# Softmax-attention stage: issuing the reciprocal-row-sum store from the scalar engine and rescheduling the scale load on the sync queue

A Trainium2 kernel in raw Bass, reviewed for correctness before it was run.

## The reference

~~~python
import math
import jax, jax.numpy as jnp
from jax import lax
import numpy as np
D_MODEL = 1024
BATCH = 1
SEQ = 2048
DEPTH = 1
EPS = 1e-6
GLA_HEADS = 4
GLA_DK = 48
GLA_DV = 96
GLA_QK_WIDTH = GLA_HEADS * GLA_DK
GLA_WIDTH = GLA_HEADS * GLA_DV
GLA_RANK = 16
GLA_GATE_NORM = 16.0
GLA_CHUNK = 64
FOX_HEADS = 6
FOX_DH = 64
FOX_WIDTH = FOX_HEADS * FOX_DH
FOX_BLOCK = 128
MEM_LEN = 256
MEM_HEADS = 4
MEM_DH = 64
MEM_WIDTH = MEM_HEADS * MEM_DH
MIX_WIDTH = GLA_WIDTH + FOX_WIDTH + MEM_WIDTH
IN_SPLITS = (GLA_QK_WIDTH, GLA_QK_WIDTH, GLA_WIDTH, GLA_RANK, GLA_WIDTH,
             FOX_WIDTH, FOX_WIDTH, FOX_WIDTH, FOX_HEADS, FOX_WIDTH,
             MEM_WIDTH, MEM_WIDTH)
IN_COLS = sum(IN_SPLITS)
kernel_name = "hymba_gla_fox_memory_block"
def rmsnorm(x, g):
    xf = x.astype(jnp.float32)
    y = xf * lax.rsqrt(jnp.mean(xf * xf, axis=-1, keepdims=True) + EPS)
    return (y * g.astype(jnp.float32)).astype(x.dtype)
def gla_chunked(q, k, v, log_a):
    B, T, H, K = q.shape
    V = v.shape[-1]
    C = GLA_CHUNK
    N = T // C
    f32 = jnp.float32
    def chunks(a):
        return a.astype(f32).reshape(B, N, C, H, -1).transpose(1, 0, 3, 2, 4)
    qc = chunks(q) * (K ** -0.5)
    kc, vc, gc = chunks(k), chunks(v), chunks(log_a)
    b = jnp.cumsum(gc, axis=3)
    b_last = b[:, :, :, -1:, :]
    q_dec = qc * jnp.exp(b)
    k_dec = kc * jnp.exp(-b)
    k_to_end = kc * jnp.exp(b_last - b)
    causal = jnp.tril(jnp.ones((C, C), f32))
    attn = jnp.einsum('nbhck,nbhsk->nbhcs', q_dec, k_dec) * causal
    o_intra = jnp.einsum('nbhcs,nbhsv->nbhcv', attn, vc)
    kv_chunk = jnp.einsum('nbhsk,nbhsv->nbhkv', k_to_end, vc)
    decay_chunk = jnp.exp(b_last[:, :, :, 0, :])
    def step(S, inp):
        kv_n, dec_n = inp
        return dec_n[..., None] * S + kv_n, S
    _, S_prev = lax.scan(step, jnp.zeros((B, H, K, V), f32), (kv_chunk, decay_chunk))
    o_inter = jnp.einsum('nbhck,nbhkv->nbhcv', q_dec, S_prev)
    o = (o_intra + o_inter).transpose(1, 0, 3, 2, 4).reshape(B, T, H, V)
    return o
def fox_attention(q, k, v, log_f):
    B, T, H, D = q.shape
    nb = T // FOX_BLOCK
    scale = D ** -0.5
    c = jnp.cumsum(log_f.astype(jnp.float32), axis=1).transpose(0, 2, 1)
    kh = k.transpose(0, 2, 1, 3)
    vh = v.transpose(0, 2, 1, 3)
    q_blocks = q.transpose(0, 2, 1, 3).reshape(B, H, nb, FOX_BLOCK, D).transpose(2, 0, 1, 3, 4)
    c_blocks = c.reshape(B, H, nb, FOX_BLOCK).transpose(2, 0, 1, 3)
    starts = jnp.arange(nb, dtype=jnp.int32) * FOX_BLOCK
    key_pos = jnp.arange(T, dtype=jnp.int32)
    def one_block(args):
        qb, cb, start = args
        s = jnp.einsum('bhqd,bhkd->bhqk', qb, kh).astype(jnp.float32) * scale
        s = s + cb[..., :, None] - c[..., None, :]
        q_pos = start + jnp.arange(FOX_BLOCK, dtype=jnp.int32)
        mask = key_pos[None, :] <= q_pos[:, None]
        p = jax.nn.softmax(jnp.where(mask, s, -jnp.inf), axis=-1)
        return jnp.einsum('bhqk,bhkd->bhqd', p.astype(vh.dtype), vh)
    out = lax.map(one_block, (q_blocks, c_blocks, starts))
    return out.transpose(1, 0, 3, 2, 4).reshape(B, T, H * D)
def memory_attention(q, mk, mv):
    B, T, H, D = q.shape
    s = jnp.einsum('bthd,bmhd->bhtm', q, mk).astype(jnp.float32) * (D ** -0.5)
    p = jax.nn.softmax(s, axis=-1)
    o = jnp.einsum('bhtm,bmhd->bthd', p.astype(mv.dtype), mv)
    return o.reshape(B, T, H * D)
def hybrid_layer(x, mem, norm_g, w_in, w_alpha_up, b_alpha, b_forget, gla_norm_g,
                 mem_norm_g, w_mem_kv, w_out):
    B, T, _ = x.shape
    h = rmsnorm(x, norm_g)
    proj = h @ w_in
    idx = [int(i) for i in np.cumsum(IN_SPLITS)[:-1]]
    (g_q, g_k, g_v, g_lr, g_gate, f_q, f_k, f_v, f_fg, f_gate,
     m_q, m_gate) = jnp.split(proj, idx, axis=-1)
    z_alpha = g_lr @ w_alpha_up + b_alpha
    log_a = jax.nn.log_sigmoid(z_alpha.astype(jnp.float32)) / GLA_GATE_NORM
    o_gla = gla_chunked(g_q.reshape(B, T, GLA_HEADS, GLA_DK),
                        g_k.reshape(B, T, GLA_HEADS, GLA_DK),
                        g_v.reshape(B, T, GLA_HEADS, GLA_DV),
                        log_a.reshape(B, T, GLA_HEADS, GLA_DK))
    o_gla = rmsnorm(o_gla, gla_norm_g).reshape(B, T, GLA_WIDTH).astype(x.dtype)
    o_gla = o_gla * jax.nn.silu(g_gate)
    log_f = jax.nn.log_sigmoid((f_fg + b_forget).astype(jnp.float32))
    o_fox = fox_attention(f_q.reshape(B, T, FOX_HEADS, FOX_DH),
                          f_k.reshape(B, T, FOX_HEADS, FOX_DH),
                          f_v.reshape(B, T, FOX_HEADS, FOX_DH), log_f)
    o_fox = o_fox.astype(x.dtype) * jax.nn.silu(f_gate)
    mkv = rmsnorm(mem, mem_norm_g) @ w_mem_kv
    M = mem.shape[1]
    mk, mv = jnp.split(mkv, 2, axis=-1)
    o_mem = memory_attention(m_q.reshape(B, T, MEM_HEADS, MEM_DH),
                             mk.reshape(B, M, MEM_HEADS, MEM_DH),
                             mv.reshape(B, M, MEM_HEADS, MEM_DH))
    o_mem = o_mem.astype(x.dtype) * jax.nn.silu(m_gate)
    mixed = jnp.concatenate([o_gla, o_fox, o_mem], axis=-1)
    return x + mixed @ w_out
def setup_inputs(seed: int = 0) -> dict:
    key = jax.random.key(seed)
    ks = jax.random.split(key, 14)
    f32 = jnp.float32
    nrm = lambda k, s: jax.random.normal(k, s, f32)
    return {
        "x": nrm(ks[0], (BATCH, SEQ, D_MODEL)),
        "mem": nrm(ks[1], (BATCH, MEM_LEN, D_MODEL)),
        "norm_g": 1.0 + 0.02 * nrm(ks[2], (DEPTH, D_MODEL)),
        "w_in": nrm(ks[3], (DEPTH, D_MODEL, IN_COLS)) * D_MODEL ** -0.5,
        "w_alpha_up": nrm(ks[4], (DEPTH, GLA_RANK, GLA_QK_WIDTH)) * GLA_RANK ** -0.5,
        "b_alpha": 0.1 * nrm(ks[5], (DEPTH, GLA_QK_WIDTH)),
        "b_forget": 2.0 + 0.5 * nrm(ks[6], (DEPTH, FOX_HEADS)),
        "gla_norm_g": 1.0 + 0.02 * nrm(ks[7], (DEPTH, GLA_DV)),
        "mem_norm_g": 1.0 + 0.02 * nrm(ks[8], (DEPTH, D_MODEL)),
        "w_mem_kv": nrm(ks[9], (DEPTH, D_MODEL, 2 * MEM_WIDTH)) * D_MODEL ** -0.5,
        "w_out": nrm(ks[10], (DEPTH, MIX_WIDTH, D_MODEL)) * MIX_WIDTH ** -0.5,
        "final_norm_g": 1.0 + 0.02 * nrm(ks[11], (D_MODEL,)),
    }
def reference(x, mem, norm_g, w_in, w_alpha_up, b_alpha, b_forget, gla_norm_g,
              mem_norm_g, w_mem_kv, w_out, final_norm_g):
    h = x
    for layer in range(DEPTH):
        h = hybrid_layer(h, mem, norm_g[layer], w_in[layer], w_alpha_up[layer],
                         b_alpha[layer], b_forget[layer], gla_norm_g[layer],
                         mem_norm_g[layer], w_mem_kv[layer], w_out[layer])
    return rmsnorm(h, final_norm_g)
_drawn_inputs = setup_inputs
def setup_inputs(seed=0):
    import zlib
    import numpy as np
    out = dict(_drawn_inputs(seed))
    spreads = {}
    factors = {'norm_g': 3.728,
     'b_alpha': 3.483,
     'gla_norm_g': 8.0,
     'mem_norm_g': 8.0,
     'final_norm_g': 2.829}
    for name, (base, spread) in spreads.items():
        noise = np.random.default_rng([zlib.crc32(name.encode()), seed]).standard_normal(out[name].shape)
        drawn = base * np.exp(spread * noise) if base else spread * noise
        out[name] = __import__('jax').numpy.asarray(drawn.astype(out[name].dtype))
    for name, factor in factors.items():
        out[name] = (out[name] * factor).astype(out[name].dtype)
    return out
~~~

## The kernel before

This version passed the check below.

Parts that the change does not touch are left out, as marked.

~~~python
import concourse.bass as bass
from concourse import mybir
from contextlib import ExitStack
F32 = mybir.dt.float32
F32R = mybir.dt.float32r
BF16 = mybir.dt.bfloat16
ALU = mybir.AluOpType
ACT = mybir.ActivationFunctionType
AX = mybir.AxisListType
P = 128
D = 1024
T = 2048
M = 256
KT = D // P
TT = T // P
EPS = 1e-6
CH = 512
NCH = T // CH
GLA_H, GLA_DK, GLA_DV, GLA_R, GLA_C, GLA_GATE = 4, 48, 96, 16, 64, 16.0
FOX_H, DH = 6, 64
MEM_H = 4
MIX_T = 8
TOK_C = FOX_H * DH + FOX_H + GLA_R
FGLR = FOX_H + GLA_R
NSPLIT, NGATE, NRAW = 8, 8, 6
NCOL = NSPLIT + NGATE + NRAW
IN = [192, 192, 384, 16, 384, 384, 384, 384, 6, 384, 256, 256]
OFF = [sum(IN[:i]) for i in range(len(IN) + 1)]
G_Q, G_K, G_V, G_LR, G_GATE, F_Q, F_K, F_V, F_FG, F_GATE, M_Q, M_GATE = OFF[:-1]
HI, LO = 0, 1
PASSES = [(HI, HI), (HI, LO), (LO, HI)]
class Scratch:
    def __init__(self, nc):
        def dram(name, shape, dt):
            return nc.dram_tensor(name, shape, dt).ap()
# ... lines 36 to 46 left out
class Pools:
# ... lines 48 to 55 left out
    def sb(self, name, shape, dt=F32, side="left"):
        return self.ctx.enter_context(self.nc.sbuf_tensor(f"{self.tag}_{name}", shape, dt, side=side))
    def ps(self, name, shape, dt=F32):
        return self.ctx.enter_context(self.nc.psum_tensor(f"{self.tag}_{name}", shape, dt))
    def sem(self, name):
        if self.cleared is None:
            return self.ctx.enter_context(self.nc.semaphore(f"{self.tag}_{name}"))
        sem = self.nc.alloc_semaphore(f"{self.tag}_{name}")
        self.cleared.append(sem)
        return sem
class Constants:
    MADE = 9
# ... lines 68 to 91 left out
def memory_keys_values(nc, scr, consts, tokens, mem, mem_norm_g, w_mem_kv):
    ident = consts.ident
    MT = M // P
    KV = 2 * MEM_H * DH
    QUARTERS = 4
    QK = KT // QUARTERS
# ... lines 98 to 241 left out
class TokenStage:
    RAW = 4
# ... lines 244 to 322 left out
def project_tokens(nc, scr, tk, hT, fglr, w_cols):
    V = FOX_H * DH
# ... lines 325 to 437 left out
class ColumnUnits:
    KINDS = ["raw"] * NRAW + ["gate"] * 3 + ["split"] * NSPLIT + ["gate"] * (NGATE - 3)
    FIRST_SPLIT = NRAW + 3
    UNITS = NCOL * NCH
    G0 = 36
    STEPS = T // P
# ... lines 444 to 456 left out
def columns_and_linear_attention(nc, scr, ident, gla_mask, tk, hT, fglr, w_cols, b_forget, w_alpha_up, b_alpha,
                                 gla_norm_g):
    CU = ColumnUnits
    R = 8
    NS = CU.STEPS
    HB = 64
    KR = HB + GLA_DK
    W2 = 2 * GLA_DV
    GV = GLA_H * GLA_DV
    RING = 4
    PAIRS = 2
    QKW = GLA_H * GLA_DK
    Z_UNITS = {10 + 2 * g: g for g in range(NCH)}
    LR_UNIT, CLEAR_UNIT = 7, 24
    gs = 1.0 / GLA_GATE
    ctx = ExitStack()
    with ctx:
# ... lines 474 to 504 left out
        S = [[k.sb(f"S{r}{p}", [KR, W2]) for p in range(PAIRS)] for r in range(RING)]
# ... lines 506 to 528 left out
        IN_DMAS = 16 * 5
        CLEARS = 4 + 1 + RING * PAIRS
        raw = scr.raw.rearrange("(j p) t -> j p t", p=P)
        with nc.Block() as block:
            @block.sync
            def _(sp):
# ... lines 535 to 568 left out
                def store_unit(u):
# ... lines 570 to 576 left out
                    else:
                        for i in (HI, LO):
                            sp.dma_start(scr.split[j - CU.FIRST_SPLIT, i, :, cols], stage[s][i][:, :]).then_inc(stored[s], 16)
                sp.wait_ge(pads, 2 * PAIRS)
                for p in range(PAIRS):
# ... lines 582 to 594 left out
                for u in range(CU.UNITS):
# ... lines 596 to 610 left out
                    n, half_step = CU.step_at(u)
                    if n is not None:
                        if half_step == 0:
                            if n + 2 < NS:
# ... lines 615 to 627 left out
            def _(pe):
                def decay_logits(g):
# ... lines 630 to 634 left out
                    for p in range(PAIRS):
                        nc.tensor.matmul(kvps[p][0:KR, :], wup[p][:, :], lr[:, g * CH:(g + 1) * CH], start=True, stop=True
                                         ).then_inc(z_done, 1)
                def key_side(n):
# ... lines 639 to 647 left out
                    for p in range(PAIRS):
                        mm = nc.tensor.matmul(aps[:, p * 2 * P:(p + 1) * 2 * P], kd[:, p, :],
                                              qpad[:, p, :, :].rearrange("r e t -> r (e t)"), start=True, stop=True)
                    mm.then_inc(attn_done, 1)
                def value_side(n):
# ... lines 653 to 658 left out
                def outputs(n):
# ... lines 660 to 662 left out
                    for p in range(PAIRS):
                        o = ops[:, p * W2:(p + 1) * W2]
                        for e in range(2):
# ... lines 666 to 668 left out
                            nc.tensor.matmul(o[GLA_C * e:GLA_C * (e + 1), :],
                                             qd[n % 2][:, p, GLA_C * e:GLA_C * (e + 1)], S[m % RING][p][:, :],
                                             start=True, stop=False, skip_group_check=True)
                        for e in range(2):
                            h = 2 * p + e
                            mm = nc.tensor.matmul(o[:, e * GLA_DV:(e + 1) * GLA_DV], am[:, h * P:(h + 1) * P],
                                                  vt[:, h * GLA_DV:(h + 1) * GLA_DV],
                                                  start=False, stop=True, skip_group_check=True)
                    mm.then_inc(o_done, 1)
                def chunk_states(n):
# ... lines 679 to 682 left out
                    for p in range(PAIRS):
                        for e in range(2):
                            rows = slice(GLA_C * e, GLA_C * (e + 1))
                            mm = nc.tensor.matmul(kvps[e][0:KR, p * W2:(p + 1) * W2], kt[rows, p * KR:(p + 1) * KR],
                                                  vt[rows, p * W2:(p + 1) * W2], start=True, stop=True)
                    mm.then_inc(kv_done, 1)
                def transposed_outputs(n):
# ... lines 690 to 700 left out
                for u in range(CU.UNITS):
# ... lines 702 to 704 left out
                    n, half_step = CU.step_at(u)
                    if n is not None:
                        if half_step == 0:
                            if n >= 1:
# ... lines 709 to 728 left out
            def _(act):
# ... lines 730 to 768 left out
                def evacuate(u):
                    j, c = divmod(u, NCH)
                    s = u % 2
                    if CU.KINDS[j] == "split":
                        act.wait_ge(projected, u + 1)
                        act.wait_ge(stored[s], CU.sent_before(u))
                        nc.scalar.activation(stage[s][HI][:, :].bitcast(F32R), cps[s][:, :], ACT.Copy).then_inc(hi_done, 1)
                    elif CU.KINDS[j] == "gate":
                        act.wait_ge(projected, u + 1)
                        act.wait_ge(stored[s], CU.sent_before(u))
# ... lines 779 to 789 left out
                for u in range(CU.UNITS):
                    if u in Z_UNITS:
                        softplus(Z_UNITS[u])
                    n, half_step = CU.step_at(u)
                    if n is not None:
                        if half_step == 0:
                            if 0 <= n < NS:
                                copy_values(n)
                                copy_keys(n)
                            if n >= 1:
                                squares(n - 1)
                        elif 0 <= n + 1 < NS:
                            exponentials(n + 1)
                    evacuate(u)
            @block.vector
            def _(dve):
# ... lines 806 to 887 left out
                def evacuate(u):
                    j, c = divmod(u, NCH)
                    s = u % 2
                    if CU.KINDS[j] == "split":
                        dve.wait_ge(hi_done, u - NCH * CU.FIRST_SPLIT + 1)
                        if c == 0:
                            dve.wait_ge(evacuated, u)
                        nc.vector.tensor_tensor(stage[s][LO][:, :].bitcast(F32R), cps[s][:, :], stage[s][HI][:, :],
                                                ALU.subtract).then_inc(evacuated, 1)
                    elif CU.KINDS[j] == "raw":
                        dve.wait_ge(projected, u + 1)
                        if u >= 2:
                            dve.wait_ge(stored[s], CU.sent_before(u))
                        nc.vector.tensor_copy(stage[s][HI][:, :], cps[s][:, :]).then_inc(evacuated, 1)
                def forget_sums():
# ... lines 903 to 906 left out
                    dve.wait_ge(dve_rows, 3)
                    nc.vector.tensor_tensor_scan(f, f, a, 0.0, ALU.add, ALU.max).then_inc(dve_rows, 1)
                dve.wait_ge(rows_copied, 1)
                dve.wait_ge(bias_loaded, 16)
                nc.vector.tensor_scalar(f, f, bf[:, 0:1], None, ALU.add).then_inc(dve_rows, 1)
                for u in range(CU.UNITS):
# ... lines 913 to 916 left out
                    n, half_step = CU.step_at(u)
                    if n is not None:
                        if half_step == 0:
                            if 0 <= n < NS:
# ... lines 921 to 934 left out
            def _(pool):
                def split(j):
                    s = j % 2
                    pool.wait_ge(cols_loaded[s], 16 * (j // 2 + 1))
# ... lines 939 to 1007 left out
                def split_mix(n):
# ... lines 1009 to 1014 left out
                    nc.gpsimd.tensor_tensor(mst[n % 2][LO][:, :, :], mx[:, :, :], mst[n % 2][HI][:, :, :].bitcast(F32),
                                            ALU.subtract).then_inc(mix_lo, 1)
                split(0)
                pool.dma_start(bf[:, :], b_forget.rearrange("a h -> h a")).then_inc(bias_loaded, 16)
                split(1)
                for p in range(PAIRS):
                    pool.memset(wup[p][:, :], 0.0).then_inc(pads, 1)
# ... lines 1022 to 1025 left out
                for u in range(CU.UNITS):
                    j, c = divmod(u, NCH)
                    if c == 0 and j >= 1 and j + 1 < NCOL:
                        split(j + 1)
                    if u == CLEAR_UNIT:
                        clear_tiles()
                    n, half_step = CU.step_at(u)
                    if n is not None:
                        if half_step == 0:
                            if n >= 1:
# ... lines 1036 to 1043 left out
class Ring:
    def __init__(self, it, per):
        self.it, self.per = it, per
    def at(self, n):
        return self.it * self.per + n
class FirstHead:
    def __init__(self, nc, ctx, scr, fox, e=0):
        self.scr, self.fox, self.e = scr, fox, e
        k = Pools(nc, ctx, f"{'fox' if fox else 'att'}{e}")
        W = T if fox else M
# ... lines 1054 to 1056 left out
        self.v = k.sb("v", [P, W // P, 2 * DH], F32R)
        self.zeroed, self.filled = k.sem("zeroed"), k.sem("filled")
        self.pieces = 1 if e else NCH
        self.loaded = [k.sem(f"loaded{g}") for g in range(self.pieces)]
    FILLS = property(lambda self: 2 if self.fox else 1)
    def loads_of(self, g):
# ... lines 1063 to 1079 left out
    def load_v(self, sp, r, g):
        head, v, scr = bass.ds(2 * r + self.e, 1), self.v, self.scr
        if self.fox:
            n = TT // self.pieces
            blocks = slice(n * g, n * (g + 1))
            self.send(sp, g, v[:, blocks, :], scr.fox_v[head, :, blocks, :].rearrange("a p b c -> (a p) b c"))
        elif g == 0:
            self.send(sp, g, v[:, :, :], scr.mem_v[head].rearrange("a p b c -> (a p) b c"))
    def load_qk(self, sp, r, g):
# ... lines 1089 to 1094 left out
        def part(tile, i):
            return scr.split[bass.ds(tile, 1), i, rows, cols].rearrange("a p t -> (a p) t")
        loads = [(qa[top, cols], part(qt, HI)), (qa[bottom, cols], part(qt, LO))]
        if fox:
            head = bass.ds(2 * r + e, 1)
            loads += [(ka[top, cols], part(r + 5, LO)), (ka[bottom, cols], part(r + 5, HI)),
                      (qb[top, cols], part(qt, HI)), (kb[top, cols], part(r + 5, HI)),
                      (qb[DH + 2:DH + 4, cols], scr.crow[0:2, head, cols].rearrange("i a t -> (i a) t")),
                      (kb[DH:DH + 2, cols], scr.crow[2:4, head, cols].rearrange("i a t -> (i a) t"))]
        elif g == 0:
            def key(i):
                return scr.mem_k[bass.ds(r, 1), i, rows, :].rearrange("a p t -> (a p) t")
# ... lines 1107 to 1109 left out
def softmax_attention(nc, scr, ident, ident_b, mask, first, opening, next_stages):
    fox = first.fox
    tag = "fox" if fox else "att"
    W = T if fox else M
    NB = W // P
    NG = T // CH
    ROUNDS = (FOX_H if fox else MEM_H) // 2
    SCALE = DH ** -0.5
    QT = CH // P
    PT = 4
    DEPTH = PT - 1 if fox else PT - 3
    AUX = DH
# ... lines 1122 to 1127 left out
                yield hd, g, i, 0, W
    def key_units(hd, g):
        for j in range(4 * (g + 1) if fox else NB):
            yield hd, g, j, max(0, j - 4 * g) if fox else 0
    turns = [(0, g) for g in range(NG)] + [(1, g) for g in reversed(range(NG))]
    keys_of = lambda g: CH * (g + 1) if fox else W
    ctx = ExitStack()
    with ctx:
        k = Pools(nc, ctx, tag)
        second = FirstHead(nc, ctx, scr, fox, e=1)
        heads = (first, second)
        qa, qb, ka, kb, v = ([getter(x) for x in heads] for getter in (
            lambda x: x.qa, lambda x: x.qb, lambda x: x.ka, lambda x: x.kb, lambda x: x.v))
        prob = [k.sb(f"prob{b}", [P, QT, W]) for b in range(2)]
        pT = [[k.sb(f"pT{b}{i}", [P, CH], F32R) for i in (HI, LO)] for b in range(PT)]
        nmax = [k.sb(f"nmax{b}", [P, CH // P, 4]) for b in range(2)]
        nm = [k.sb(f"nm{b}", [P, CH // P]) for b in range(2)]
        rsum = [k.sb(f"rsum{b}", [P, CH // P]) for b in range(2)]
        rinv = [k.sb(f"rinv{b}", [P, CH // P]) for b in range(2)]
        gate = [k.sb(f"gate{b}", [DH, CH]) for b in range(2)]
        low = [k.sb(f"low{b}", [DH, CH]) for b in range(2)]
        scale = [k.sb(f"scale{b}", [DH, CH]) for b in range(2)]
        o = [k.sb(f"o{b}", [DH, CH]) for b in range(2)]
        om = [[k.sb(f"om{b}{i}", [DH, CH], F32R) for i in (HI, LO)] for b in range(2)]
        sps = [k.ps(f"sps{b}", [P, CH]) for b in range(2)]
        TPS = 4
        tps = [k.ps(f"tps{b}", [P, CH]) for b in range(TPS)]
        ops = [k.ps(f"ops{b}", [P, CH]) for b in range(2)]
        names = ("pool_goes gate_scaled gate_loaded0 gate_loaded1 scored negated maxed expd transposed pt_hi pt_lo "
                 "weighed inverted inv_stored copied added scale_loaded0 scale_loaded1 gated o_hi o_lo stored0 stored1 "
                 "sp_goes").split()
        (pool_goes, gate_scaled, gate_loaded0, gate_loaded1, scored, negated, maxed, expd, transposed, pt_hi, pt_lo,
         weighed, inverted, inv_stored, copied, added, scale_loaded0, scale_loaded1, gated, o_hi, o_lo, stored0,
         stored1, sp_goes) = map(k.sem, names)
        gate_loaded, stored, scale_loaded = (gate_loaded0, gate_loaded1), (stored0, stored1), (scale_loaded0, scale_loaded1)
        n_scores = sum(len(list(score_units(*t))) for t in turns)
        n_keys = sum(len(list(key_units(*t))) for t in turns)
        n_turns = len(turns)
        def at_turn(t):
            return (sum(len(list(score_units(*x))) for x in turns[:t]),
                    sum(len(list(key_units(*x))) for x in turns[:t]))
        def plan(t, last):
            units = list(key_units(*turns[t]))
            ahead = [] if last and t + 1 == n_turns else list(score_units(*turns[(t + 1) % n_turns]))
            done, tiles, out = 0, 0, []
            for m in range(len(units)):
                upto = min(len(ahead), -(-len(ahead) * (m + 1) * (4 if fox else 3) // (3 * len(units))))
                ready = (done if fox and m + 1 < len(units) else upto) * QT // len(ahead) if ahead else 0
                out.append((units[m], list(range(done, upto)), list(range(tiles, ready))))
                done, tiles = upto, ready
            return ahead, out
        def ends(t, m):
            return t >= 1 and m == (3 if fox else 1)
        def rounds(eng, round_):
            with eng.Fori(0, ROUNDS - 1) as r:
                round_(r, False)
            round_(ROUNDS - 1, True)
        with nc.Block() as block:
            @block.sync
            def _(sp):
                def load_gate(r, t):
                    e, g = turns[t]
                    src = scr.gates[bass.ds(r + (3 if fox else 6), 1), DH * e:DH * (e + 1), g * CH:(g + 1) * CH]
                    sp.dma_start(gate[t % 2][:, :], src.rearrange("a p t -> (a p) t")).then_inc(gate_loaded[t % 2], 16)
                for head in opening[:1]:
                    head.first_loads(sp)
                load_gate(0, 0)
                load_gate(0, 1)
                second.first_loads(sp)
                for head in opening[1:]:
                    head.first_loads(sp)
                for stage in next_stages:
                    stage.first_loads(sp)
                def store_inverses(r, t):
                    b = t % 2
                    sp.wait_ge(inverted, r * n_turns + t + 1)
                    sp.wait_ge(gate_scaled, r * n_turns + max(t - 1, 0))
                    sp.sem_inc(sp_goes, 1)
                    sp.dma_start(scr.inv[b].rearrange("(i p) -> p i", p=P), rinv[b][:, :],
                                 allow_slow_non_contiguous=True).then_inc(inv_stored, 16)
                def load_scale(r, t):
                    b = t % 2
                    sp.wait_ge(inv_stored, 16 * (r * n_turns + t + 1))
                    sp.sem_inc(sp_goes, 1)
                    sp.dma_start(scale[b][:, :], scr.inv[b].partition_broadcast(DH)).then_inc(scale_loaded[b], 16)
                def round_(r, last):
                    for t, (e, g) in enumerate(turns):
                        if t + 1 < n_turns:
                            store_inverses(r, t + 1)
                        elif not last:
                            store_inverses(r + 1, 0)
                        sp.wait_ge(o_lo, r * n_turns + t + 1)
                        sp.sem_inc(sp_goes, 1)
                        for i in (HI, LO):
                            dst = scr.mix[i, 4 * g:4 * g + 4, DH * e:DH * (e + 1), bass.ds(r + (3 if fox else 6), 1), :]
                            sp.dma_start(dst.rearrange("a p b t -> p a (b t)"),
                                         om[t % 2][i][:, :].rearrange("p (a t) -> p a t", t=P).bitcast(F32)
                                         ).then_inc(stored[t % 2], 16)
                        if t + 1 < n_turns:
                            load_scale(r, t + 1)
                        elif not last:
                            load_scale(r + 1, 0)
                        if t + 2 < n_turns:
                            load_gate(r, t + 2)
                        elif not last:
                            load_gate(r + 1, t + 2 - n_turns)
                        if not last and t + 2 in (n_turns // 2, n_turns):
                            sp.wait_ge(scored, r * n_scores + at_turn(t + 2)[0])
                            sp.sem_inc(sp_goes, 1)
                            for piece in range(heads[e].pieces):
                                heads[e].load_qk(sp, r + 1, piece)
                        if not last and t + 1 in (n_turns // 2, n_turns):
                            for piece in range(heads[e].pieces):
                                heads[e].load_v(sp, r + 1, piece)
                store_inverses(0, 0)
                load_scale(0, 0)
                rounds(sp, round_)
                for b in range(2):
                    sp.wait_ge(stored[b], 16 * ROUNDS * n_turns)
            @block.tensor
            def _(pe):
                def round_(r, last, prologue=False):
                    S, K, G, E = Ring(r, n_scores), Ring(r, n_keys), Ring(r, n_turns), Ring(r, QT * n_turns)
                    def scores(u, n):
                        e, g, i, c, w = u
                        if i == 0 and c == 0 and e == 0:
                            pe.wait_ge(first.loaded[g], (r + 1 + n // n_scores) * 16 * first.loads_of(g))
                        if n == n_scores // 2:
                            pe.wait_ge(second.loaded[0], (r + 1) * 16 * second.loads_of(0))
                        if n >= 2:
                            pe.wait_ge(negated, S.at(n - 1))
                        qcols = slice((4 * g + i) * P, (4 * g + i + 1) * P)
                        wide = max(w, 2 * P)
                        kcols = slice(c * CH, c * CH + wide)
                        diagonal = fox and c == g
                        nc.tensor.matmul(sps[n % 2][:, 0:wide], qa[e][:, qcols], ka[e][:, kcols],
                                         start=True, stop=False)
                        if diagonal:
                            nc.tensor.matmul(sps[n % 2][:, w - P:w], ident_b[:, :], mask[:, :],
                                             start=False, stop=False, skip_group_check=True)
                        mm = nc.tensor.matmul(sps[n % 2][:, 0:wide], qb[e][:, qcols], kb[e][:, kcols],
                                              start=False, stop=True)
                        mm.then_inc(scored, 1)
                    def transposes(u, n, t, q0):
                        e, g, j, i0 = u
                        pe.wait_ge(pt_lo, K.at(max(n - TPS + 1, 0)))
                        for i in range(i0, QT):
                            if q0:
                                pe.wait_ge(expd, E.at(QT * t + i + 1))
                            mm = nc.tensor.transpose(tps[n % TPS][:, i * P:(i + 1) * P],
                                                     prob[t % 2][:, i, j * P:(j + 1) * P], ident[:, :])
                        mm.then_inc(transposed, 1)
                    def weigh(u, n, t, first, last):
                        e, g, j, i0 = u
                        if first:
                            pe.wait_ge(copied, 2 * G.at(max(t - 1, 0)))
                        for i in (HI, LO):
                            if i == HI:
                                pe.wait_ge(pt_hi, K.at(n + 1))
                            else:
                                pe.wait_ge(pt_lo, K.at(n + 1))
                            mm = nc.tensor.matmul(ops[t % 2][:, i0 * P:CH], v[e][:, j, :], pT[n % PT][i][:, i0 * P:CH],
                                                  start=(first and i == HI), stop=(last and i == LO),
                                                  skip_group_check=True)
                        mm.then_inc(weighed, 1)
                    if prologue:
# ... lines 1294 to 1296 left out
                    waiting = []
                    for t in range(n_turns):
                        k0, s1 = at_turn(t)[1], at_turn(t + 1)[0]
                        ahead, steps = plan(t, last)
                        for m, (u, made, _) in enumerate(steps):
                            transposes(u, k0 + m, t, m == 0)
                            for a in made:
                                scores(ahead[a], s1 + a)
                            waiting.append((u, k0 + m, t, m == 0, m == len(steps) - 1))
                            if len(waiting) > DEPTH:
                                weigh(*waiting.pop(0))
                    for x in waiting:
                        weigh(*x)
                round_(0, False, prologue=True)
                rounds(pe, round_)
            @block.scalar
            def _(act):
                def round_(r, last, prologue=False):
                    K, G, E = Ring(r, n_keys), Ring(r, n_turns), Ring(r, QT * n_turns)
                    def exponentials(t, i):
                        w = keys_of(turns[t % n_turns][1]) - (CH - P * (i + 1) if fox else 0)
                        act.wait_ge(maxed, E.at(QT * t + i + 1))
                        nc.scalar.activation(prob[t % 2][:, i, 0:w], prob[t % 2][:, i, 0:w], ACT.Exp,
                                             bias=nm[t % 2][:, i:i + 1], scale=-1.0,
                                             accum_out=rsum[t % 2][:, i:i + 1]).then_inc(expd, 1)
                    def pt_high(u, n):
                        e, g, j, i0 = u
                        act.wait_ge(transposed, K.at(n + 1))
                        act.wait_ge(weighed, K.at(max(n - PT + 1, 0)))
                        nc.scalar.activation(pT[n % PT][HI][:, i0 * P:CH], tps[n % TPS][:, i0 * P:CH], ACT.Copy
                                             ).then_inc(pt_hi, 1)
                    def copy_out(t):
                        act.wait_ge(weighed, K.at(at_turn(t + 1)[1]))
                        act.wait_ge(o_lo, G.at(max(t - 1, 0)))
                        nc.scalar.activation(o[t % 2][:, :], ops[t % 2][0:DH, :], ACT.Copy).then_inc(copied, 1)
                        nc.scalar.activation(low[t % 2][:, :], ops[t % 2][DH:P, :], ACT.Copy).then_inc(copied, 1)
                    if prologue:
                        for i in range(QT):
                            exponentials(0, i)
                        return
                    for t in range(n_turns):
                        k0 = at_turn(t)[1]
                        for m, (u, _, tiles) in enumerate(plan(t, last)[1]):
                            pt_high(u, k0 + m)
                            for i in tiles:
                                exponentials(t + 1, i)
                            if ends(t, m):
                                copy_out(t - 1)
                    copy_out(n_turns - 1)
                round_(0, False, prologue=True)
                rounds(act, round_)
            @block.vector
            def _(dve):
                def round_(r, last, prologue=False):
                    S, K, G, E = Ring(r, n_scores), Ring(r, n_keys), Ring(r, n_turns), Ring(r, QT * n_turns)
                    def negate(u, n, t):
                        e, g, i, c, w = u
                        dve.wait_ge(scored, S.at(n + 1))
                        if t >= 1 and i == 0 and c == 0:
                            dve.wait_ge(transposed, K.at(at_turn(t - 1)[1]))
                        nc.vector.tensor_scalar(prob[t % 2][:, i, c * CH:c * CH + w], sps[n % 2][:, 0:w], -SCALE, None,
                                                ALU.mult, ALU.min, accum_out=nmax[t % 2][:, i, c:c + 1]
                                                ).then_inc(negated, 1)
                        if c == (g if fox else 0):
                            dve.wait_ge(negated, S.at(n + 1))
                            nc.vector.tensor_reduce(nm[t % 2][:, i:i + 1], nmax[t % 2][:, i, 0:c + 1], AX.X, ALU.min
                                                    ).then_inc(maxed, 1)
                    def pt_low(u, n):
                        e, g, j, i0 = u
                        dve.wait_ge(pt_hi, K.at(n + 1))
                        nc.vector.tensor_tensor(pT[n % PT][LO][:, i0 * P:CH], tps[n % TPS][:, i0 * P:CH],
                                                pT[n % PT][HI][:, i0 * P:CH].bitcast(F32), ALU.subtract
                                                ).then_inc(pt_lo, 1)
                    def invert(t):
                        dve.wait_ge(expd, E.at(QT * (t + 1)))
                        dve.wait_ge(inv_stored, 16 * G.at(max(t - 1, 0)))
                        nc.vector.reciprocal(rinv[t % 2][:, :], rsum[t % 2][:, :]).then_inc(inverted, 1)
                    if prologue:
                        for n, u in enumerate(score_units(*turns[0])):
                            negate(u, n, 0)
                        return
                    for t in range(n_turns):
                        k0, s1 = at_turn(t)[1], at_turn(t + 1)[0]
                        ahead, steps = plan(t, last)
                        invert(t)
                        for m, (u, made, _) in enumerate(steps):
# ... lines 1383 to 1385 left out
                for head in opening:
                    head.first_fill(nc.vector)
                round_(0, False, prologue=True)
                rounds(dve, round_)
            @block.gpsimd
            def _(pool):
                second.first_fill(pool)
                pool.wait_ge(second.filled, second.FILLS)
                def round_(r, last):
                    G = Ring(r, n_turns)
                    def gated_output(t):
                        b = t % 2
                        pool.wait_ge(gate_loaded[b], 16 * (r * (n_turns // 2) + t // 2 + 1))
                        pool.wait_ge(scale_loaded[b], 16 * (r * (n_turns // 2) + t // 2 + 1))
                        nc.gpsimd.tensor_tensor(gate[b][:, :], scale[b][:, :], gate[b][:, :], ALU.mult
                                                ).then_inc(gate_scaled, 1)
                        pool.wait_ge(copied, 2 * G.at(t + 1))
                        nc.gpsimd.tensor_tensor(o[b][:, :], o[b][:, :], low[b][:, :], ALU.add).then_inc(added, 1)
                        pool.wait_ge(gate_scaled, G.at(t + 1))
                        pool.wait_ge(added, G.at(t + 1))
                        nc.gpsimd.tensor_tensor(o[b][:, :], o[b][:, :], gate[b][:, :], ALU.mult).then_inc(gated, 1)
                        pool.wait_ge(gated, G.at(t + 1))
                        pool.wait_ge(stored[b], 32 * (r * (n_turns // 2) + t // 2))
                        pool.sem_inc(pool_goes, 1)
                        nc.gpsimd.tensor_scalar(om[b][HI][:, :], o[b][:, :], 1.0, 1.0, ALU.mult, ALU.mult).then_inc(o_hi, 1)
                        pool.wait_ge(o_hi, G.at(t + 1))
                        nc.gpsimd.tensor_tensor(om[b][LO][:, :], o[b][:, :], om[b][HI][:, :].bitcast(F32),
                                                ALU.subtract).then_inc(o_lo, 1)
                    for t in range(n_turns):
                        for m, (u, _, _) in enumerate(plan(t, last)[1]):
                            if ends(t, m):
                                gated_output(t - 1)
                    gated_output(n_turns - 1)
                rounds(pool, round_)
class OutWeights:
    RAW = 3
    def __init__(self, nc, ctx, w_out, final_norm_g):
# ... lines 1423 to 1425 left out
        self.raw = [k.sb(f"raw{s}", [P, D]) for s in range(self.RAW)]
        self.loaded, self.g_loaded = [k.sem(f"loaded{s}") for s in range(self.RAW)], k.sem("g_loaded")
    def load(self, sp, kk):
        sp.dma_start(self.raw[kk % self.RAW][:, :], self.w_out[0, kk * P:(kk + 1) * P, :]
# ... lines 1430 to 1435 left out
def project_out(nc, scr, out, x, weights):
    x_t = x[0].rearrange("(t p) d -> t p d", p=P)
    out_t = out[0].rearrange("(t p) d -> t p d", p=P)
    NC = D // CH
    RAW, w_raw, g = weights.RAW, weights.raw, weights.g
    ctx = ExitStack()
    with ctx:
# ... lines 1443 to 1449 left out
        names = ("w_hi w_lo mix_loaded0 mix_loaded1 x_loaded0 x_loaded1 projected added "
                 "squared mean_done filled rstd_done normed stored0 stored1 sp_goes").split()
        (w_hi, w_lo, mix_loaded0, mix_loaded1, x_loaded0, x_loaded1, projected, added,
         squared, mean_done, filled, rstd_done, normed, stored0, stored1, sp_goes) = map(k.sem, names)
        w_loaded, mix_loaded = weights.loaded, (mix_loaded0, mix_loaded1)
        x_loaded, stored = (x_loaded0, x_loaded1), (stored0, stored1)
        with nc.Block() as block:
            @block.sync
            def _(sp):
# ... lines 1459 to 1470 left out
                with sp.Fori(1, TT // 2) as h:
                    for s in range(2):
                        t = 2 * h + s
                        sp.wait_ge(projected, t - 1)
                        sp.sem_inc(sp_goes, 1)
                        sp.wait_ge(added, t - 1)
                        sp.sem_inc(sp_goes, 1)
                        load(t, s)
            @block.tensor
            def _(pe):
                def tile(h, s, first):
                    t = 2 * h + s
                    pe.wait_ge(mix_loaded[s], 32 * (h + 1))
                    if not first:
                        pe.wait_ge(added, t - 1)
                    for kk in range(MIX_T):
# ... lines 1487 to 1494 left out
                for s in range(2):
                    tile(0, s, True)
                with pe.Fori(1, TT // 2) as h:
                    for s in range(2):
# ... lines 1499 to 1543 left out
def hymba_block(nc, out, x, mem, norm_g, w_cols, w_tok, w_alpha_up, b_alpha, b_forget, gla_norm_g, mem_norm_g,
# ... lines 1545 to 1547 left out
    with ctx:
# ... lines 1549 to 1562 left out
        weights_out = OutWeights(nc, ctx, w_out, final_norm_g)
        fox_head, att_ctx = FirstHead(nc, ctx, scr, fox=True), ExitStack()
        with att_ctx:
            att_head = FirstHead(nc, att_ctx, scr, fox=False)
# ... lines 1567 to 1569 left out
_OUTS = [((1, T, D), "float32")]
# ... lines 1571 to 1583 left out
def kernel(**inputs):
# ... lines 1585 to 1589 left out
    for name, a in laid_out(inputs).items():
        arrays[f"in_{name}"] = a
        args[name] = nc.dram_tensor(f"in_{name}", a.shape, mybir.dt.from_np(a.dtype), kind="ExternalInput").ap()
    shape, dtype = _OUTS[0]
    out = nc.dram_tensor("out_0", shape, mybir.dt.from_np(np.dtype(dtype)), kind="ExternalOutput").ap()
# ... lines 1595 to 1598 left out
~~~

## The change

The per-turn store of the reciprocal row sums `rinv` to `scr.inv` moves from the sync engine to the scalar engine, just after the first `pt_high` of the turn. The sync engine then only issues the broadcast `load_scale`, one step earlier, before it waits for the previous turn's `o_lo`. This takes a wait and a slow element-wise store off the sync queue, so the scale should be in place before gpsimd needs it. The old guards move with the code, and a new `act_goes` semaphore plays the part on ACT that `sp_goes` plays on SP.

~~~diff
--- before.py
+++ after.py
@@ -1154,12 +1154,12 @@
         tps = [k.ps(f"tps{b}", [P, CH]) for b in range(TPS)]
         ops = [k.ps(f"ops{b}", [P, CH]) for b in range(2)]
         names = ("pool_goes gate_scaled gate_loaded0 gate_loaded1 scored negated maxed expd transposed pt_hi pt_lo "
                  "weighed inverted inv_stored copied added scale_loaded0 scale_loaded1 gated o_hi o_lo stored0 stored1 "
-                 "sp_goes").split()
+                 "sp_goes act_goes").split()
         (pool_goes, gate_scaled, gate_loaded0, gate_loaded1, scored, negated, maxed, expd, transposed, pt_hi, pt_lo,
          weighed, inverted, inv_stored, copied, added, scale_loaded0, scale_loaded1, gated, o_hi, o_lo, stored0,
-         stored1, sp_goes) = map(k.sem, names)
+         stored1, sp_goes, act_goes) = map(k.sem, names)
         gate_loaded, stored, scale_loaded = (gate_loaded0, gate_loaded1), (stored0, stored1), (scale_loaded0, scale_loaded1)
         n_scores = sum(len(list(score_units(*t))) for t in turns)
         n_keys = sum(len(list(key_units(*t))) for t in turns)
         n_turns = len(turns)
@@ -1197,37 +1197,27 @@
                 for head in opening[1:]:
                     head.first_loads(sp)
                 for stage in next_stages:
                     stage.first_loads(sp)
-                def store_inverses(r, t):
-                    b = t % 2
-                    sp.wait_ge(inverted, r * n_turns + t + 1)
-                    sp.wait_ge(gate_scaled, r * n_turns + max(t - 1, 0))
-                    sp.sem_inc(sp_goes, 1)
-                    sp.dma_start(scr.inv[b].rearrange("(i p) -> p i", p=P), rinv[b][:, :],
-                                 allow_slow_non_contiguous=True).then_inc(inv_stored, 16)
                 def load_scale(r, t):
                     b = t % 2
                     sp.wait_ge(inv_stored, 16 * (r * n_turns + t + 1))
+                    sp.wait_ge(gate_scaled, r * n_turns + max(t - 1, 0))
                     sp.sem_inc(sp_goes, 1)
                     sp.dma_start(scale[b][:, :], scr.inv[b].partition_broadcast(DH)).then_inc(scale_loaded[b], 16)
                 def round_(r, last):
                     for t, (e, g) in enumerate(turns):
                         if t + 1 < n_turns:
-                            store_inverses(r, t + 1)
+                            load_scale(r, t + 1)
                         elif not last:
-                            store_inverses(r + 1, 0)
+                            load_scale(r + 1, 0)
                         sp.wait_ge(o_lo, r * n_turns + t + 1)
                         sp.sem_inc(sp_goes, 1)
                         for i in (HI, LO):
                             dst = scr.mix[i, 4 * g:4 * g + 4, DH * e:DH * (e + 1), bass.ds(r + (3 if fox else 6), 1), :]
                             sp.dma_start(dst.rearrange("a p b t -> p a (b t)"),
                                          om[t % 2][i][:, :].rearrange("p (a t) -> p a t", t=P).bitcast(F32)
                                          ).then_inc(stored[t % 2], 16)
-                        if t + 1 < n_turns:
-                            load_scale(r, t + 1)
-                        elif not last:
-                            load_scale(r + 1, 0)
                         if t + 2 < n_turns:
                             load_gate(r, t + 2)
                         elif not last:
                             load_gate(r + 1, t + 2 - n_turns)
@@ -1238,9 +1228,8 @@
                                 heads[e].load_qk(sp, r + 1, piece)
                         if not last and t + 1 in (n_turns // 2, n_turns):
                             for piece in range(heads[e].pieces):
                                 heads[e].load_v(sp, r + 1, piece)
-                store_inverses(0, 0)
                 load_scale(0, 0)
                 rounds(sp, round_)
                 for b in range(2):
                     sp.wait_ge(stored[b], 16 * ROUNDS * n_turns)
@@ -1329,16 +1318,25 @@
                         act.wait_ge(weighed, K.at(at_turn(t + 1)[1]))
                         act.wait_ge(o_lo, G.at(max(t - 1, 0)))
                         nc.scalar.activation(o[t % 2][:, :], ops[t % 2][0:DH, :], ACT.Copy).then_inc(copied, 1)
                         nc.scalar.activation(low[t % 2][:, :], ops[t % 2][DH:P, :], ACT.Copy).then_inc(copied, 1)
+                    def store_inverses(t):
+                        b = t % 2
+                        act.wait_ge(inverted, G.at(t + 1))
+                        act.wait_ge(gate_scaled, G.at(max(t - 1, 0)))
+                        act.sem_inc(act_goes, 1)
+                        act.dma_start(scr.inv[b].rearrange("(i p) -> p i", p=P), rinv[b][:, :],
+                                      allow_slow_non_contiguous=True).then_inc(inv_stored, 16)
                     if prologue:
                         for i in range(QT):
                             exponentials(0, i)
                         return
                     for t in range(n_turns):
                         k0 = at_turn(t)[1]
                         for m, (u, _, tiles) in enumerate(plan(t, last)[1]):
                             pt_high(u, k0 + m)
+                            if m == 0:
+                                store_inverses(t)
                             for i in tiles:
                                 exponentials(t + 1, i)
                             if ends(t, m):
                                 copy_out(t - 1)
~~~

## The check

The check is the build for the chip, then a run in the instruction-level simulator with its race detector on. The run must end, and the outputs must be finite and agree with the reference within bounds. The ways it can end:

A. it passes
B. a data race: two accesses to the same memory (SBUF, PSUM or DRAM) that nothing orders, a PSUM bank conflict among them
C. a semaphore race: a wait that different increments can meet, or an increment or clear that is not ordered with a wait and can change what the wait sees
D. deadlock or hang: instructions wait on each other for ever, whether the build finds the cycle, the simulator stops, or the run times out
E. NaN or inf turns up in an output or on the way
F. wrong values: finite, but they differ from the reference by more than the check allows
G. a read of memory that was never written or still holds another tile's data, or an access out of bounds
H. the build refuses the kernel: no space, an operand or instruction that the hardware rules do not allow, or a check of the builder such as low-precision accumulation
I. the chip stops the program with an error

## The review, before the run

Here `n_turns` = 8 per round. Fox runs 3 rounds and memory attention runs 2.

**Counts.** `store_inverses(t)` runs once per turn at `m == 0`, and every turn has at least two key units. The prologue returns before it. So `inv_stored` rises by 16 per turn, 128 per round, matching `16 * (r * n_turns + t + 1)`. `scale_loaded[b]` still gets four loads per round. Safe.

**`scr.inv[b]`, write after read.** Store t waits for `gate_scaled` ≥ 8r + t − 1. So product t−2 is done, and with it load t−2 of the same parity. For t = 0 the wait is 8r, which covers turns 6 and 7 of the previous round. Safe.

**`scale[b]`, written earlier now.** `load_scale` took over `sp.wait_ge(gate_scaled, r * n_turns + max(t - 1, 0))`. The reader t−2 is finished. `scale_loaded[b]` for t−2 has also been waited for by gpsimd. Safe.

**`gate`, `om`, `o`, `low`, `rsum`.** Their orders are unchanged. `load_gate(t+2)` still follows the `o_lo` wait.

**Deadlock.**
- ACT at turn t needs `invert(t)`, whose exponentials ACT issued during turn t−1, and store t−2, already issued.
- It also needs product t−2, whose scale load SP issues in iteration t−3. That iteration depends only on `o_lo` of turn t−4 and on ACT's store t−2.
- At a round boundary, SP iteration 7 waits for store 0 of the next round. ACT reaches it needing product 7, whose load SP issued in iteration 6. PE needs the second head's reload only around turn 3 of the next round.

No cycle.

**Shapes and dtypes.** The DMA has the same access pattern as before, on another hardware queue. One extra semaphore per stage is cheap. Numerics are untouched.

**`inv_stored`: the place that deserves the least trust.** Formerly SP issued store t+1 only after `load_scale(t)` had waited for `inv_stored` ≥ 16(8r + t + 1). One store was in flight at a time, so a single semaphore was enough. That serialisation is gone, so what orders store t+1 after store t completes has to be found again.
- ACT's `act.wait_ge(inverted, G.at(t + 1))`, taken for turn t+1, reaches back to `invert(t+1)`. That instruction waits for `inv_stored` ≥ `16 * G.at(t)`, which covers stores through t−1 only.
- `act.wait_ge(gate_scaled, G.at(max(t - 1, 0)))`, taken for turn t+1, covers products through t−1, hence stores through t−1.
- `copy_out(t-1)` waits for `o_lo` through turn t−3.
- The PE and DVE waits in between (`transposed`, `weighed`, `maxed`) do not involve SP's scale load.

Nothing covers store t. In round 0, stores 0 and 1 are the plainest case: for store 1 the `gate_scaled` bound is 0, and `invert(1)` waits for `inv_stored` ≥ 0. Both DMAs may add to `inv_stored` while `load_scale(0, 0)` waits for 16. Part of store 1 can fill the count before store 0 has landed. `invert(2)`, which reuses `rinv[0]`, also waits for 16 and has the same ambiguity.

Sharing ACT's queue does not close this. The Trainium skill's "DMA: Bandwidth & Descriptors" says a DMA's increments arrive per SDMA engine, completion is not FIFO per issuing engine, and each in-flight slot needs its own semaphore. The surrounding code does this: `gate_loaded`, `scale_loaded` and `stored` are split by parity, while `inv_stored` stays single.

In simulated time store 0 probably lands long before store 1 is issued, so values would be right and no memory conflict need appear. A detector working from ordering would still report a wait that two unordered DMAs can meet. The main doubt is whether it treats DMAs on one queue as ordered. Splitting `inv_stored` by parity would close the hole.

A 0.25, B 0.05, C 0.62, D 0.03, E 0.005, F 0.015, G 0.01, H 0.015, I 0.005

Forecast: C.

## The result

The version failed with a semaphore race.

~~~text
SemaphoreRace: DVE (I-7562) waits for semaphore $197 att_inv_stored >= 16, which can be met by Activation (I-7144) (incremented it to 16) and also by Activation (I-7162) (incremented it to 32): on hardware the wait may pass after either.
~~~

## The repair

A later version passed the same check. Against the failing version:

~~~diff
--- before.py
+++ after.py
@@ -1148,24 +1148,25 @@
         low = [k.sb(f"low{b}", [DH, CH]) for b in range(2)]
         scale = [k.sb(f"scale{b}", [DH, CH]) for b in range(2)]
         o = [k.sb(f"o{b}", [DH, CH]) for b in range(2)]
         om = [[k.sb(f"om{b}{i}", [DH, CH], F32R) for i in (HI, LO)] for b in range(2)]
         sps = [k.ps(f"sps{b}", [P, CH]) for b in range(2)]
         TPS = 4
         tps = [k.ps(f"tps{b}", [P, CH]) for b in range(TPS)]
         ops = [k.ps(f"ops{b}", [P, CH]) for b in range(2)]
         names = ("pool_goes gate_scaled gate_loaded0 gate_loaded1 scored negated maxed expd transposed pt_hi pt_lo "
-                 "weighed inverted inv_stored copied added scale_loaded0 scale_loaded1 gated o_hi o_lo stored0 stored1 "
+                 "weighed inverted inv_stored0 inv_stored1 copied added scale_loaded0 scale_loaded1 gated o_hi o_lo stored0 stored1 "
                  "sp_goes act_goes").split()
         (pool_goes, gate_scaled, gate_loaded0, gate_loaded1, scored, negated, maxed, expd, transposed, pt_hi, pt_lo,
-         weighed, inverted, inv_stored, copied, added, scale_loaded0, scale_loaded1, gated, o_hi, o_lo, stored0,
+         weighed, inverted, inv_stored0, inv_stored1, copied, added, scale_loaded0, scale_loaded1, gated, o_hi, o_lo, stored0,
          stored1, sp_goes, act_goes) = map(k.sem, names)
-        gate_loaded, stored, scale_loaded = (gate_loaded0, gate_loaded1), (stored0, stored1), (scale_loaded0, scale_loaded1)
+        gate_loaded, stored = (gate_loaded0, gate_loaded1), (stored0, stored1)
+        scale_loaded, inv_stored = (scale_loaded0, scale_loaded1), (inv_stored0, inv_stored1)
         n_scores = sum(len(list(score_units(*t))) for t in turns)
         n_keys = sum(len(list(key_units(*t))) for t in turns)
         n_turns = len(turns)
         def at_turn(t):
             return (sum(len(list(score_units(*x))) for x in turns[:t]),
                     sum(len(list(key_units(*x))) for x in turns[:t]))
         def plan(t, last):
             units = list(key_units(*turns[t]))
             ahead = [] if last and t + 1 == n_turns else list(score_units(*turns[(t + 1) % n_turns]))
@@ -1194,19 +1195,19 @@
                 load_gate(0, 0)
                 load_gate(0, 1)
                 second.first_loads(sp)
                 for head in opening[1:]:
                     head.first_loads(sp)
                 for stage in next_stages:
                     stage.first_loads(sp)
                 def load_scale(r, t):
                     b = t % 2
-                    sp.wait_ge(inv_stored, 16 * (r * n_turns + t + 1))
+                    sp.wait_ge(inv_stored[b], 16 * (r * (n_turns // 2) + t // 2 + 1))
                     sp.wait_ge(gate_scaled, r * n_turns + max(t - 1, 0))
                     sp.sem_inc(sp_goes, 1)
                     sp.dma_start(scale[b][:, :], scr.inv[b].partition_broadcast(DH)).then_inc(scale_loaded[b], 16)
                 def round_(r, last):
                     for t, (e, g) in enumerate(turns):
                         if t + 1 < n_turns:
                             load_scale(r, t + 1)
                         elif not last:
                             load_scale(r + 1, 0)
@@ -1319,19 +1320,19 @@
                         act.wait_ge(o_lo, G.at(max(t - 1, 0)))
                         nc.scalar.activation(o[t % 2][:, :], ops[t % 2][0:DH, :], ACT.Copy).then_inc(copied, 1)
                         nc.scalar.activation(low[t % 2][:, :], ops[t % 2][DH:P, :], ACT.Copy).then_inc(copied, 1)
                     def store_inverses(t):
                         b = t % 2
                         act.wait_ge(inverted, G.at(t + 1))
                         act.wait_ge(gate_scaled, G.at(max(t - 1, 0)))
                         act.sem_inc(act_goes, 1)
                         act.dma_start(scr.inv[b].rearrange("(i p) -> p i", p=P), rinv[b][:, :],
-                                      allow_slow_non_contiguous=True).then_inc(inv_stored, 16)
+                                      allow_slow_non_contiguous=True).then_inc(inv_stored[b], 16)
                     if prologue:
                         for i in range(QT):
                             exponentials(0, i)
                         return
                     for t in range(n_turns):
                         k0 = at_turn(t)[1]
                         for m, (u, _, tiles) in enumerate(plan(t, last)[1]):
                             pt_high(u, k0 + m)
                             if m == 0:
@@ -1361,19 +1362,19 @@
                                                     ).then_inc(maxed, 1)
                     def pt_low(u, n):
                         e, g, j, i0 = u
                         dve.wait_ge(pt_hi, K.at(n + 1))
                         nc.vector.tensor_tensor(pT[n % PT][LO][:, i0 * P:CH], tps[n % TPS][:, i0 * P:CH],
                                                 pT[n % PT][HI][:, i0 * P:CH].bitcast(F32), ALU.subtract
                                                 ).then_inc(pt_lo, 1)
                     def invert(t):
                         dve.wait_ge(expd, E.at(QT * (t + 1)))
-                        dve.wait_ge(inv_stored, 16 * G.at(max(t - 1, 0)))
+                        dve.wait_ge(inv_stored[t % 2], 16 * (r * (n_turns // 2) + t // 2))
                         nc.vector.reciprocal(rinv[t % 2][:, :], rsum[t % 2][:, :]).then_inc(inverted, 1)
                     if prologue:
                         for n, u in enumerate(score_units(*turns[0])):
                             negate(u, n, 0)
                         return
                     for t in range(n_turns):
                         k0, s1 = at_turn(t)[1], at_turn(t + 1)[0]
                         ahead, steps = plan(t, last)
                         invert(t)
~~~

## Why

The fault lies where `store_inverses` meets the single semaphore `inv_stored`. The new store on ACT ends with `allow_slow_non_contiguous=True).then_inc(inv_stored, 16)`, once per turn for both parities. Two engines count on it:
- DVE, in `dve.wait_ge(inv_stored, 16 * G.at(max(t - 1, 0)))`
- SP, in `sp.wait_ge(inv_stored, 16 * (r * n_turns + t + 1))`

In the version before, SP issued store t+1 only after `load_scale` for turn t, which had itself waited for store t to complete. So one store was in flight at a time, and a running total named one store. The move to ACT dropped that order.

For turn t+1, ACT waits before its store for `inverted` ≥ `8r + t + 2` and `gate_scaled` ≥ `8r + t`. The first reaches `invert(t+1)`, whose own wait is `inv_stored` ≥ 16(8r + t), that is, stores through t−1. The second reaches products through t−1, and through their scale loads again stores through t−1. Neither reaches store t.

The message's value fixes the trip. `16 * G.at(max(t - 1, 0))` equals 16 only for r = 0, t = 2, so the waiter is `invert(2)` of the memory-attention stage (`att`) in round 0. The increments to 16 and to 32 match the first two stores, those of turns 0 and 1. For store 1 the `gate_scaled` bound is 0, and `invert(1)` waits for 0. Nothing therefore holds store 1 back until store 0 is done, and nothing places it after the wait in `invert(2)`. That wait means "store 0 has read `rinv[0]`", but increments from store 1 can help to meet it.

The repair makes `inv_stored` a pair indexed by `t % 2`. Its working lines are these:
- `.then_inc(inv_stored[b], 16)` in the store, with the two new names that allocate the pair.
- `16 * (r * (n_turns // 2) + t // 2 + 1)` in `load_scale`.
- `16 * (r * (n_turns // 2) + t // 2)` in `invert`.

Each round makes four stores per parity, so 4r + t//2 counts the earlier stores of that parity, and 4r + t//2 + 1 includes store t.

This cures the fault and does not merely quiet the checker, because stores of one parity are ordered by waits on that parity's own semaphore. Store t waits for `inverted`, so it follows `invert(t)`, which waits for store t−2. It also waits for `gate_scaled` ≥ `8r + t - 1`, so it follows product t−2. That product waited for the load of turn t−2, which SP issued after its own wait on store t−2. Hence no later store of the parity can be issued before both waits for the earlier one have passed. At t = 0 and t = 1 the same holds for turns 6 and 7 of the previous round.

At t = 0 DVE's new wait no longer covers turn 7 of the previous round. That store reads `rinv[1]`, not the `rinv[0]` about to be written, so nothing is lost. The split of the `gate_loaded`, `stored`, `scale_loaded` assignment over two lines is layout apart from adding the pair. `act_goes` and the guards on `gate_scaled` stay as they were.

The evidence does not settle why DVE's wait was named and not SP's in `load_scale(0, 0)`, which has the same ambiguity. Parts of the repair were not run separately.

## On a chip

It could do harm. The Trainium skill's "DMA: Bandwidth & Descriptors" says that two DMAs in flight on one semaphore can satisfy a wait before the earlier has landed, and reports stale reads seen on trn2; here SP could load an old `scr.inv[0]`, or `invert(2)` could overwrite `rinv[0]` while store 0 still reads it. Store 0 would have to lag until store 1 is under way, and how likely that is on a chip was not run.

## The review in hindsight

The forecast was C, and the fault was the one named. The step that decided it was to ask what the old place on SP had ordered besides its written guards: "One store was in flight at a time, so a single semaphore was enough. That serialisation is gone". The review then followed each wait ACT takes before store t+1 and found that none of them reaches past store t−1. It also picked out round 0, stores 0 and 1, and `invert(2)`, the wait the tool reported.

It called stores 0 and 1 the plainest case and named SP's wait in `load_scale(0, 0)` before that of `invert(2)`, while the tool named DVE's wait; both rest on the same missing order. Its open doubt, whether the detector treats DMAs of one queue as ordered, is answered by the run: both increments come from Activation and were still reported.

The split by parity it proposed is the repair that later passed.

## What to carry to other kernels

When a DMA moves to another engine, list the orders that the old program position gave it for free, not only the guards written beside it. For every completion semaphore on which a wait counts DMA k but not DMA k+1, check that DMA k+1 cannot be issued until DMA k is done or each such wait has passed; a correct total of increments does not show this. If it can, give each slot its own semaphore, restate every wait in per-slot counts and check the order again within each slot, since the issuing engine's queue does not order completions.
